# A change to a kernel

A Trainium2 kernel in raw Bass. Each change is traced through the code before it is run; then its result is given, and at the end why.

## The inputs

From the reference program:

~~~python
D_MODEL = 1024
BATCH = 1
SEQ = 4096
DEPTH = 1
DEC_BATCH = 1
DEC_SEQ = 64
PAST_LEN = 512
CHUNK = 64
GROUP_W = D_MODEL // 4
D_MIX = 4 * GROUP_W
N_SPLITS = 11
IN_COLS = N_SPLITS * GROUP_W
CONV_A_W = 3
CONV_B_W = 31
POOL_WINDOWS = (2, 4, 8, 16)
POOL_GROUPS = len(POOL_WINDOWS)
POOL_CH = GROUP_W // POOL_GROUPS
POOL_HIST = max(POOL_WINDOWS) - 1
N_MEM = 256
MEM_HEADS = 4
MEM_HEAD_DIM = GROUP_W // MEM_HEADS
EPS = 1e-6
kernel_name = 'hymba_conv_pool_memory_streaming_encoder'
_drawn_inputs = setup_inputs
def setup_inputs(seed: int = 0) -> dict:
    key = jax.random.key(seed)
    ks = jax.random.split(key, 24)
    f = jnp.float32
    nrm = lambda k, shape, scale: jax.random.normal(k, shape, f) * scale
    return {
        'x_prompt': nrm(ks[0], (BATCH, SEQ, D_MODEL), 1.0),
        'x_sample': nrm(ks[1], (DEC_BATCH, DEC_SEQ, D_MODEL), 1.0),
        'mem_prompt': nrm(ks[2], (BATCH, N_MEM, D_MODEL), 1.0),
        'state_conv_a': nrm(ks[3], (DEPTH, DEC_BATCH, CONV_A_W - 1, GROUP_W), 1.0),
        'state_conv_b': nrm(ks[4], (DEPTH, DEC_BATCH, CONV_B_W - 1, GROUP_W), 1.0),
        'state_pool': nrm(ks[5], (DEPTH, DEC_BATCH, POOL_HIST, GROUP_W), 1.0),
        'cache_mem_k': nrm(ks[6], (DEPTH, DEC_BATCH, N_MEM, MEM_HEADS, MEM_HEAD_DIM), 1.0),
        'cache_mem_v': nrm(ks[7], (DEPTH, DEC_BATCH, N_MEM, MEM_HEADS, MEM_HEAD_DIM), 1.0),
        'norm_g': 1.0 + nrm(ks[8], (DEPTH, D_MODEL), 0.05),
        'w_in': nrm(ks[9], (DEPTH, D_MODEL, IN_COLS), D_MODEL ** -0.5),
        'conv_a_w': nrm(ks[10], (DEPTH, CONV_A_W, GROUP_W), CONV_A_W ** -0.5),
        'conv_b_w': nrm(ks[11], (DEPTH, CONV_B_W, GROUP_W), CONV_B_W ** -0.5),
        'conv_b_bias': nrm(ks[12], (DEPTH, GROUP_W), 0.02),
        'ln_b_g': 1.0 + nrm(ks[13], (DEPTH, GROUP_W), 0.05),
        'ln_b_b': nrm(ks[14], (DEPTH, GROUP_W), 0.02),
        'pool_w': nrm(ks[15], (DEPTH, POOL_GROUPS, POOL_CH, POOL_CH), POOL_CH ** -0.5),
        'pool_bias': nrm(ks[16], (DEPTH, GROUP_W), 0.02),
        'pool_scale': 1.0 + nrm(ks[17], (DEPTH, GROUP_W), 0.1),
        'mem_norm_g': 1.0 + nrm(ks[18], (DEPTH, D_MODEL), 0.05),
        'w_mem_k': nrm(ks[19], (DEPTH, D_MODEL, GROUP_W), D_MODEL ** -0.5),
        'w_mem_v': nrm(ks[20], (DEPTH, D_MODEL, GROUP_W), D_MODEL ** -0.5),
        'w_out': nrm(ks[21], (DEPTH, D_MIX, D_MODEL), D_MIX ** -0.5),
        'final_norm_g': 1.0 + nrm(ks[22], (D_MODEL,), 0.05),
    }
def setup_inputs(seed=0):
    import zlib
    import numpy as np
    out = dict(_drawn_inputs(seed))
    spreads = {}
    factors = {'state_pool': 2.917,
     'conv_b_bias': 8.0,
     'ln_b_g': 5.349,
     'ln_b_b': 21.346,
     'pool_bias': 8.0,
     'state_conv_a': 2.729,
     'cache_mem_k': 3.6,
     'cache_mem_v': 2.778,
     'pool_scale': 3.488}
    for name, (base, spread) in spreads.items():
        noise = np.random.default_rng([zlib.crc32(name.encode()), seed]).standard_normal(out[name].shape)
        drawn = base * np.exp(spread * noise) if base else spread * noise
        out[name] = __import__('jax').numpy.asarray(drawn.astype(out[name].dtype))
    for name, factor in factors.items():
        out[name] = (out[name] * factor).astype(out[name].dtype)
    return out
~~~

## The kernel

This version passes the check below. Parts that the changes do not touch are left out, as marked.

~~~python
from contextlib import ExitStack
import concourse.bass as bass
from concourse import mybir
F32 = mybir.dt.float32
F32R = mybir.dt.float32r
F16 = mybir.dt.float16
BF16 = mybir.dt.bfloat16
I32 = mybir.dt.int32
ACT = mybir.ActivationFunctionType
ALU = mybir.AluOpType
AX = mybir.AxisListType
P = 128
D = 1024
KT = D // P
GW = 256
# ... lines 16 to 18 left out
SEQ, SAMPLE = 4096, 64
N = 256
CHUNKS = SEQ // N
LAST = CHUNKS - 1
TA, TB, HP = 3, 31, 15
HA, HB = TA - 1, TB - 1
HEADS, HD, NMEM = 4, 64, 256
PAIRS, MT = HEADS // 2, NMEM // P
WINDOWS = (2, 4, 8, 16)
EPS = 1e-6
HALF = 512
SPLIT = {"a_b": 0, "a_c": 1, "a_x": 2, "a_g": 3, "b_v": 4, "b_a": 5, "b_g": 6, "c_u": 7, "c_g": 8,
# ... lines 31 to 44 stand in the diff
PIECES = 2 * KT
# ... lines 46 to 51 left out
RSQRT = 4 + 2 * NEWTON
# ... lines 53 to 59 stand in the diff
                    final_norm_g, y_prompt, y_sample, new_a_p, new_b_p, new_c_p, new_k, new_v,
                    new_a_s, new_b_s, new_c_s):
    ctx = ExitStack()
    with ctx:
        def sb(name, shape, dt=F32):
            return ctx.enter_context(nc.sbuf_tensor(name, shape, dt))
        def sem(name):
            return ctx.enter_context(nc.semaphore(name))
# ... lines 68 to 73 left out
        h_hi = sb("h_hi", [P, KT, N], F16)
        h_lo = sb("h_lo", [P, KT, N], F16)
        y_hi = sb("y_hi", [P, KT, N], F32R)
        y_lo = sb("y_lo", [P, KT, N], F32R)
        xb = sb("xb", [P, D])
        ob = sb("ob", [P, 2, D])
# ... lines 80 to 97 left out
        sa = sb("sa", [P, CT, S2 + N])
# ... lines 99 to 104 stand in the diff
        pw_hi = sb("pw_hi", [P, CT, P], F32R)
        pw_lo = sb("pw_lo", [P, CT, P], F32R)
# ... lines 107 to 112 stand in the diff
        ones = sb("ones", [P, P])
# ... lines 114 to 129 left out
        U = [ctx.enter_context(nc.psum_tensor(f"u{b}", [P, HALF], F32)) for b in range(3)]
        sps = ctx.enter_context(nc.psum_tensor("sps", [P, 2, HALF], F32))
        qps = ctx.enter_context(nc.psum_tensor("qps", [P, 2, HALF], F32))
# ... lines 133 to 137 left out
            def at(self, i, k):
                return i * self.per + k
        def signal(name, per=1):
            return Signal(name, per)
        def needed(value):
            return type(value) is not int or value > 0
# ... lines 144 to 152 left out
        mn_hi, mn_lo, kw_hi, kw_lo, kvp, kv_ok, kv_in, ktp, kt_h, kt_l, v_h, v_l = (
            signal(n) for n in ("mn_hi", "mn_lo", "kw_hi", "kw_lo", "kvp", "kv_ok", "kv_in", "ktp",
                                "kt_h", "kt_l", "v_h", "v_l"))
        st_in, stp, st_ok, stored_st = (signal(n) for n in ("st_in", "stp", "st_ok", "stored_st"))
# ... lines 157 to 162 stand in the diff
        bn_s, ln_v, zt_ok, zs_ok, bg_ok, yb_ok = (
            signal("bn_s", 2), signal("ln_v", RSQRT + 2 * NEWTON), signal("zt_ok"),
            signal("zs_ok"), signal("bg_ok"), signal("yb_ok"))
# ... lines 166 to 176 left out
        r_ok, o_sq, o_v, o_ok = signal("r_ok", 4), signal("o_sq", 2), signal("o_v", RSQRT + 2 * NEWTON), signal("o_ok")
        def slot(i, name):
            if type(i) is int and i == 0:
# ... lines 180 to 188 stand in the diff
                   "x_g": (xg_ok, 1), "zb": (zs_ok, 1)}
        EMPTIED |= {f"w{g}": (wscl_ok, 3 * g + 1) for g in range(NG)}
        def emptied(i, name):
            if type(i) is int and i == 0:
                n = FIRST.index(name) - 3
# ... lines 194 to 211 stand in the diff
            return [(t, t * P, min(P, n - t * P)) for t in range((n + P - 1) // P)]
# ... lines 213 to 226 left out
        def _(sp):
# ... lines 228 to 248 left out
            sp.wait_ge(u_ready.sem, FIRST.index("t1") + 1)
# ... lines 250 to 264 left out
            sp.wait_ge(kw_lo.sem, KT)
            load_split(NG - 1)
            sp.wait_ge(kv_ok.sem, 2)
            for dst, off in ((new_k, 0), (new_v, GW)):
                sp.dma_start(dst[0, 0].rearrange("(t p) h d -> p t (h d)", p=P), kv[:, :, off:off + GW]).then_inc(kv_in.sem, 16)
            def store_states(k, outs):
                sp.wait_ge(st_ok.sem, 2 * k + 2)
                (a, b, c) = outs
# ... lines 273 to 279 stand in the diff
                    if not (type(i) is int and i == 0):
# ... lines 281 to 286 stand in the diff
                        sp.wait_ge(d_ok.sem, d_ok.at(i, 1))
                    elif q == 7:
                        sp.wait_ge(u_ready.sem, slot(i, "zb")[0])
                    elif q >= RAW or q < 4 and not (type(i) is int and i == 0):
                        sp.wait_ge(wo_lo_ok.sem, wo_lo_ok.at(i, q - RAW + 1))
                    half, k = q // KT, K_ORDER[q % KT]
                    sp.dma_start(raws[q % RAW], w_out_v[half, k]).then_inc(raw_in[q % RAW].sem, 16)
                    if type(i) is int and i == LAST and q == KT:
                        sp.wait_ge(y_lo_ok.sem, y_lo_ok.at(LAST, 4))
                        for src, off in ((cache_mem_k, 0), (cache_mem_v, GW)):
                            sp.dma_start(kv_s[:, :, off:off + GW], src[0, 0].rearrange("(t p) h d -> p t (h d)", p=P)).then_inc(kv_in.sem, 16)
# ... lines 298 to 310 stand in the diff
                for t, _, m in tiles(n):
                    sp.dma_start(y_here[t], ob[0:m, t, :]).then_inc(stored[t].sem, 16)
# ... lines 313 to 326 stand in the diff
            sp.wait_ge(stored[1].sem, stored[1].at(CHUNKS, 0))
        @block.tensor
        def _(pe):
            def three(out, a_hi, a_lo, b_hi, b_lo, first, last):
# ... lines 331 to 339 stand in the diff
                        pe.wait_ge(*free)
                    _, bank = slot(i, name)
                    for k in range(4):
                        c = (4 * h + k) * P
                        ins = nc.tensor.transpose(bank[:, k * P:k * P + m], rows[0:m, c:c + P], ident[0:m, 0:m])
                    ins.then_inc(u_ready.sem, 1)
            def weight_sums(g):
# ... lines 347 to 349 left out
                _, bank = slot(0, f"w{g}")
                nc.tensor.matmul(bank[:, 0:CT], ones[:, :], tiny[:, :], start=True, stop=False)
                pe.wait_ge(wsq_ok.sem, CT * (g + 1))
                nc.tensor.matmul(bank[:, 0:CT], ones[:, :], w_sq[:, CT * g:CT * g + CT], start=False,
                                 stop=True).then_inc(u_ready.sem, 1)
            def project(i, n, name):
                free = emptied(i, name)
                if free:
# ... lines 358 to 364 stand in the diff
                    for k in range(KT):
                        f = pos(name) + c
                        ins = three(bank[:, c * N:c * N + n], w_hi[:, f, k, :], w_lo[:, f, k, :],
                                    h_hi[:, k, 0:n], h_lo[:, k, 0:n], k == 0, k == KT - 1)
                ins.then_inc(u_ready.sem, 1)
# ... lines 370 to 412 left out
            def mix(i, n):
# ... lines 414 to 416 left out
                _, bank = slot(i, "mix")
# ... lines 418 to 424 left out
            def z_rows(i, n):
# ... lines 426 to 428 left out
                _, bank = slot(i, "zf")
# ... lines 430 to 434 left out
                ins.then_inc(u_ready.sem, 1)
            def z_back(i, n):
# ... lines 437 to 439 left out
                _, bank = slot(i, "zb")
                pe.wait_ge(zt_ok.sem, zt_ok.at(i, 1))
                for t, t0, m in tiles(n):
                    for c in range(CT):
# ... lines 444 to 450 stand in the diff
                else:
                    pe.wait_ge(pt_lo_ok.sem, pt_lo_ok.at(i, 4))
                for a in range(KT):
                    q = half * KT + a
                    if half == 0 and a % CT == 0:
                        pe.wait_ge(y_lo_ok.sem, y_lo_ok.at(i, a // CT + 1))
                    pe.wait_ge(wo_lo_ok.sem, wo_lo_ok.at(i, q + 1))
                    k, s = K_ORDER[a], q % WST
                    for t, t0, m in tiles(n):
                        ins = three(banks[0:m, t, :], y_hi[:, k, t0:t0 + m], y_lo[:, k, t0:t0 + m],
                                    wo_hi[:, s, :], wo_lo[:, s, :], a == 0, a == KT - 1)
# ... lines 462 to 469 stand in the diff
                else:
                    pe.wait_ge(kv_in.sem, 64)
                    pe.wait_ge(yx_ok.sem, yx_ok.at(LAST, 1))
# ... lines 473 to 477 left out
            def memory_transposes(t, rows):
                pe.wait_ge(x_scaled.sem, 2 + t + 1)
# ... lines 480 to 484 left out
            def memory_products():
                pe.wait_ge(mn_lo.sem, 4)
                for k in range(KT):
                    pe.wait_ge(kw_lo.sem, k + 1)
                    for t in range(MT):
# ... lines 490 to 496 stand in the diff
                    g = ORDER.index(name) + AHEAD
# ... lines 498 to 526 left out
                z_rows(i, n)
# ... lines 528 to 537 stand in the diff
                        ins = nc.tensor.transpose(sps[0:ln, b, off + c * P:off + (c + 1) * P],
# ... lines 539 to 546 stand in the diff
            pe.wait_ge(c_in.sem, 16 * 7)
# ... lines 548 to 559 stand in the diff
            for c in range(CT):
                nc.tensor.transpose(ops[:, c * P:c * P + HB], z[0:HB, 0, c * P:(c + 1) * P], ident[0:HB, 0:HB])
                nc.tensor.transpose(ops[:, c * P + 32:c * P + 32 + HP], z[0:HP, 1, c * P:(c + 1) * P], ident[0:HP, 0:HP])
                ins = nc.tensor.transpose(ops[:, c * P + 64:c * P + 64 + HA], yc[0:HA, 1, c * P:(c + 1) * P], ident[0:HA, 0:HA])
# ... lines 564 to 570 stand in the diff
        def _(act):
            def at(i, name):
                n, bank = slot(i, name)
                act.wait_ge(u_ready.sem, n)
                return bank[:, :].rearrange("p (c n) -> p c n", c=CT)
# ... lines 576 to 581 left out
            def squares(j, m, i=0, rows=xb, loaded=None):
                act.wait_ge(loaded or x_in.sem, 16 if loaded else 16 * (j - 3))
                if needed(j):
                    act.wait_ge(x_v.sem, RSQRT * j)
                if needed(o_sq.at(i, 0)):
# ... lines 587 to 598 stand in the diff
                    act.wait_ge(o_piece.sem, o_piece.at(i, q - WST + 1))
                nc.scalar.activation(wo_hi[:, q % WST, :], raws[q % RAW], ACT.Copy).then_inc(wo_hi_ok.sem, 1)
# ... lines 601 to 632 left out
            def probs_hi(i, n, p):
# ... lines 634 to 636 left out
                for h in range(2):
                    src = qps[:, h, :].rearrange("p (k n) -> p k n", k=MT)[:, :, 0:n]
# ... lines 639 to 642 left out
            def keys_values_hi(k):
# ... lines 644 to 650 left out
                for t in range(MT):
                    src = (kv, kv_s)[k][:, t, GW:2 * GW].rearrange("p (a h d) -> p a h d", a=PAIRS, h=2)
                    dst = v_hi[:, t].rearrange("p a (s d) -> p a s d", s=3)[:, :, 0::2, :]
# ... lines 654 to 660 left out
            def memory_hi(t):
                for h in range(2):
                    src = mem_t[2 * t + h].rearrange("p (k c) -> p k c", k=4)
                    act.wait_ge(mt_ready.sem, 2 * t + h + 1)
                    nc.scalar.activation(y_hi[:, 4 * h:4 * h + 4, t * P:(t + 1) * P], src, ACT.Copy).then_inc(mn_hi.sem, 1)
            def kw(k):
                b = k % 4
                act.wait_ge(kw_in[b].sem, 32 * (k // 4 + 1))
                if needed(k - WST + 1):
                    act.wait_ge(kvp.sem, k - WST + 1)
# ... lines 671 to 676 stand in the diff
                        if g + AHEAD + 1 < NG:
                            w_squares(g + AHEAD + 1)
                if needed(y_lo_ok.at(i, 0)):
# ... lines 680 to 684 left out
                if first:
                    memory_hi(0)
                    memory_hi(1)
# ... lines 688 to 695 stand in the diff
                    for k in range(4, KT):
                        kw(k)
                    act.wait_ge(pw_in.sem, 64)
                    nc.scalar.activation(pw_hi[:, :, :], ya[:, 0, :].rearrange("p (c m) -> p c m", c=CT), ACT.Copy).then_inc(pw_ok.sem, 1)
                    act.wait_ge(kvp.sem, KT)
                    nc.scalar.activation(kv[:, :, :], sps[:, :, :], ACT.Copy).then_inc(kv_ok.sem, 2)
# ... lines 702 to 709 left out
# ... lines 710 to 721 stand in the diff
# ... lines 722 to 727 left out
# ... lines 728 to 733 stand in the diff
# ... lines 734 to 738 left out
                u = at(i, "zb")
                for c in range(CT):
# ... lines 741 to 757 stand in the diff
                    act.wait_ge(o_v.sem, o_v.at(i, 0))
                for t, _, m in tiles(n):
# ... lines 760 to 766 stand in the diff
                    states_ok(i - LAST)
            squares(0, P, rows=ob[:, 0], loaded=first_in[0].sem)
            act.wait_ge(gx_in.sem, 16)
            nc.scalar.activation(junkw[:, 0, :], gx[:, :], ACT.Square, accum_out=G_SQ).then_inc(gsq_ok.sem, 1)
# ... lines 771 to 779 stand in the diff
            squares(2, P, loaded=first_in[2].sem)
            w_squares(2)
# ... lines 782 to 793 stand in the diff
            def at(i, name):
                n, bank = slot(i, name)
                dve.wait_ge(u_ready.sem, n)
                return bank[:, :].rearrange("p (c n) -> p c n", c=CT)
# ... lines 798 to 815 left out
            def rows_rms(j, m):
                dve.wait_ge(x_sq.sem, j + 1)
                if needed(j):
                    dve.wait_ge(x_scaled.sem, j)
                rsqrt(x_v, 0, RSQRT * j, X_SQ[0:m, 0:1], X_V[0:m, 0:1], X_SH[0:m, 0:1], X_Y[0:m, 0:1], 1.0 / D)
            def rows_scale(j, m, gain=gx, rows=xb):
# ... lines 822 to 834 stand in the diff
                                        wo_hi[:, q % WST, :].bitcast(F32), ALU.subtract).then_inc(wo_lo_ok.sem, 1)
# ... lines 836 to 845 left out
            def w_scale(g):
                n, bank = slot(0, f"w{g}")
# ... lines 848 to 865 left out
            def taps(i, n, k0, k1):
                for k in range(k0, k1):
                    for c in range(CT):
                        w = cst[:, c, R_BW + k:R_BW + k + 1]
                        if k == 0:
                            ins = nc.vector.tensor_scalar(z[:, c, 0:n], glu[:, c, k:k + n], w,
                                                          cst[:, c, R_BIAS:R_BIAS + 1], ALU.mult, ALU.add)
                        else:
                            dve.wait_ge(conv_step.sem, conv_step.at(i, 2 * (k - 1) + c + 1))
                            ins = nc.vector.scalar_tensor_tensor(z[:, c, 0:n], glu[:, c, k:k + n], w, z[:, c, 0:n],
                                                                 ALU.mult, ALU.add)
                        ins.then_inc(conv_step.sem, 1)
# ... lines 878 to 897 left out
            def probs_lo(i, n, p):
                for h in range(2):
                    dve.wait_ge(pt_hi_ok.sem, pt_hi_ok.at(i, 2 * p + h + 1))
                    src = qps[:, h, :].rearrange("p (k n) -> p k n", k=MT)[:, :, 0:n]
                    nc.vector.tensor_tensor(pt_lo[:, h, :, 0:n], src, pt_hi[:, h, :, 0:n].bitcast(F32), ALU.subtract).then_inc(pt_lo_ok.sem, 1)
            def memory_lo(t):
                for h in range(2):
                    dve.wait_ge(mn_hi.sem, 2 * t + h + 1)
                    src = mem_t[2 * t + h].rearrange("p (k c) -> p k c", k=4)
                    o = (slice(None), slice(4 * h, 4 * h + 4), slice(t * P, (t + 1) * P))
                    nc.vector.tensor_tensor(y_lo[o], src, y_hi[o].bitcast(F32), ALU.subtract).then_inc(mn_lo.sem, 1)
            def kw(k):
                b = k % 4
                dve.wait_ge(kw_hi.sem, k + 1)
                nc.vector.tensor_tensor(wo_lo[:, k % WST, :], raw[:, b, :],
                                        wo_hi[:, k % WST, :].bitcast(F32), ALU.subtract).then_inc(kw_lo.sem, 1)
# ... lines 914 to 919 stand in the diff
# ... lines 920 to 943 left out
# ... lines 944 to 951 stand in the diff
# ... lines 952 to 957 left out
                if first:
# ... lines 959 to 962 left out
                    nc.vector.tensor_tensor(pw_lo[:, :, :], ya[:, 0, :].rearrange("p (c m) -> p c m", c=CT),
                                            pw_hi[:, :, :].bitcast(F32), ALU.subtract).then_inc(pw_ok.sem, 1)
                    prepare(3)
                    keys_values_lo(0)
                    taps(i, n, 10, 11)
# ... lines 968 to 975 stand in the diff
                    normalise(i - 1, N)
                prepare(4)
# ... lines 978 to 983 stand in the diff
                if needed(yc_ok.at(i, 0)):
# ... lines 985 to 1020 left out
                for c in range(CT):
                    f = pos("a_b") + c
                    dve.wait_ge(conv_a.sem, conv_a.at(i, 2 * (TA - 1) + c + 1))
                    nc.vector.scalar_tensor_tensor(ya[:, c, 0:n], u[:, c, 0:n], inv[:, f:f + 1],
# ... lines 1025 to 1031 stand in the diff
                    dve.wait_ge(zt_ok.sem, zt_ok.at(i, 0))
                n_zf, bank = slot(i, "zf")
                dve.wait_ge(u_ready.sem, n_zf)
                for t, _, m in tiles(n):
# ... lines 1036 to 1057 left out
                                        gate[:, 2, :, 0:n], ALU.mult).then_inc(yx_ok.sem, 1)
# ... lines 1059 to 1078 stand in the diff
                dve.wait_ge(o_sq.sem, o_sq.at(i, nt))
                if needed(o_ok.at(i, 0)):
# ... lines 1081 to 1096 left out
            def keys_values_lo(k):
# ... lines 1098 to 1101 left out
                for t in range(MT):
                    src = (kv, kv_s)[k][:, t, GW:2 * GW].rearrange("p (a h d) -> p a h d", a=PAIRS, h=2)
# ... lines 1104 to 1122 left out
            rows_rms(0, P)
            gain_scale()
# ... lines 1125 to 1133 stand in the diff
            nc.vector.tensor_tensor(pbs[:, :], cst[:, :, R_PB], cst[:, :, R_PS], ALU.mult).then_inc(consts_ok.sem, 1)
            rows_rms(2, P)
            dve.wait_ge(gm_in.sem, 16)
            rows_scale(2, P, gm)
            w_low(1)
# ... lines 1139 to 1150 stand in the diff
                nc.vector.tensor_copy(cu[:, c, 0:HP], ops[:, c * P + 32:c * P + 32 + HP])
                ins = nc.vector.tensor_copy(va[:, c, 0:HA], ops[:, c * P + 64:c * P + 64 + HA])
            ins.then_inc(hist_ok.sem, 3)
            dve.wait_ge(hist_ok.sem, hist_ok.at(CHUNKS, 3))
# ... lines 1155 to 1158 left out
        def _(pool):
# ... lines 1160 to 1163 left out
            def chunk(i, n):
                first = type(i) is int and i == 0
                pool.wait_ge(cu_ok.sem, cu_ok.at(i, 1))
                if needed(zs_ok.at(i, 0)):
                    pool.wait_ge(zs_ok.sem, zs_ok.at(i, 0))
                nc.gpsimd.tensor_tensor(sa[:, :, 0:S2 + n], cu[:, :, 1:HP + n], cu[:, :, 0:HP + n - 1], ALU.add).then_inc(win_ok.sem, 1)
                pool.wait_ge(win_ok.sem, win_ok.at(i, 1))
                nc.gpsimd.tensor_tensor(sb_[:, :, 0:S4 + n], sa[:, :, 2:S2 + n], sa[:, :, 0:S2 + n - 2], ALU.add).then_inc(win_ok.sem, 1)
                pool.wait_ge(win_ok.sem, win_ok.at(i, 2))
                nc.gpsimd.tensor_tensor(sa[:, 1, 6:S2 + n], sb_[:, 1, 4:S4 + n], sb_[:, 1, 0:S4 + n - 4], ALU.add).then_inc(win_ok.sem, 1)
                pool.wait_ge(win_ok.sem, win_ok.at(i, 3))
                r = slice(HD, P)
                last = nc.gpsimd.tensor_tensor(sb_[r, 1, S4:S4 + n], sa[r, 1, S2:S2 + n], sa[r, 1, S2 - 8:S2 + n - 8], ALU.add)
                if first:
                    last.then_inc(ramp_s.sem, 1)
                    pool.wait_ge(ramp_s.sem, 5)
                    nc.gpsimd.tensor_tensor(sa[0:HD, :, S2:S2 + 16], sa[0:HD, :, S2:S2 + 16], ramp[0:HD], ALU.mult)
                    last = nc.gpsimd.tensor_tensor(sb_[r, :, S4:S4 + 16], sb_[r, :, S4:S4 + 16], ramp[r], ALU.mult)
                last.then_inc(win_ok.sem, 1)
                pool.wait_ge(win_ok.sem, win_ok.at(i, 4))
                y_low(i, n, 0, ya[:, :, 0:n], 0)
                pool.wait_ge(cg_ok.sem, cg_ok.at(i, 1))
                pool.wait_ge(mix_ok.sem, mix_ok.at(i, 1))
                nc.gpsimd.tensor_tensor(yc[:, :, 0:n], yc[:, :, 0:n], gate[:, 1, :, 0:n], ALU.mult).then_inc(yc_ok.sem, 1)
                pool.wait_ge(yc_ok.sem, yc_ok.at(i, 1))
                y_low(i, n, 4, yc[:, :, 0:n], 1)
                y_low(i, n, 6, gate[:, 2, :, 0:n], 2)
                y_low(i, n, 2, z[:, :, 0:n], 3)
# ... lines 1192 to 1220 left out
    for k, shape in enumerate(_OUTS):
# ... lines 1222 to 1225 left out
~~~

## The check

Each version is built for the chip and then run in the instruction-level simulator with its race detector on. The run must end, and the outputs must be finite and agree with the reference within bounds. A version can fail by a data race, a semaphore race, a deadlock, NaN or inf, wrong values, a read of memory that it has not written, or a refusal by the build. The simulator fills memory that was never written with NaN and refuses most reads of bytes that still belong to an earlier tile.

## Change 1, to the kernel above

~~~diff
--- before.py
+++ after.py
@@ -31,14 +31,14 @@
          "x_q": 9, "x_g": 10}
 ORDER = ["b_a", "b_v", "x_q", "c_u", "a_c", "a_x", "a_b", "a_g", "b_g", "c_g", "x_g"]
 SLOTS = ["b_a", "b_v", "x_q", "c_u", "a_c", "a_x", "a_b", "a_g", "mix", "b_g", "zf", "c_g", "x_g",
-         "zb", "t0", "t1", "t2", "t3"]
+         "zb"]
 AHEAD = 3
 FIRST = ["t0", "t1", "t2", "t3", "w0", "w1"]
 for _n, _g in enumerate(ORDER):
     FIRST += {"b_g": ["mix"], "c_g": ["zf"]}.get(_g, []) + [_g]
     FIRST += [f"w{AHEAD - 1}"] if _n == 0 else []
     FIRST += [f"w{_n + AHEAD}"] if _n + AHEAD < NG else []
-FIRST += ["zb", "n0", "n1", "n2", "n3"]
+FIRST += ["zb"]
 NFIRST = len(FIRST)
 Y_ORDER = [0, 4, 6, 2]
 K_ORDER = [k + c for k in Y_ORDER for c in range(CT)]
@@ -53,7 +53,7 @@
 EXP_MASK = 0x7F800000
 G_TOP, W_TOP, INV_SHIFT = 200 << 23, 205 << 23, 24 << 23
 TINY = 2.0 ** -86
-SCRATCH = 1024
+SCRATCH = 512
 def encoder_program(nc, x_prompt, x_sample, mem_prompt, state_conv_a, state_conv_b, state_pool,
                     cache_mem_k, cache_mem_v, norm_g, w_in, conv_a_w, conv_b_w, conv_b_bias, ln_b_g,
                     ln_b_b, pool_w, pool_bias, pool_scale, mem_norm_g, w_mem_k, w_mem_v, w_out,
@@ -99,6 +99,7 @@
         sb_ = sb("sb4", [P, CT, S4 + N])
         zt = sa[:, :, :].rearrange("p a b -> p (a b)")[:, 0:2 * GW].rearrange("p (t c) -> p t c", t=2)
         junk = sb("junk", [P, D], BF16)
+        row16 = sb("row16", [P, 2, D], F16)
         raws = [raw[:, b, :] for b in range(4)] + [kv[:, b, :] for b in range(MT)] + [
             win[:, :, :].rearrange("p a b -> p (a b)")[:, 0:HALF] for win in (sb_, sa)]
         kv_s = gate[:, 0:MT, :, :].rearrange("p b c n -> p b (c n)")
@@ -107,6 +108,7 @@
         gf = sb("gf", [P, D])
         gx = sb("gx", [P, D])
         gm = sb("gm", [P, D])
+        row16s = [row16, gm[:, :].bitcast(F16).rearrange("p (s d) -> p s d", s=2)]
         junkw = sb("junkw", [P, 2, D], BF16)
         iramp = sb("iramp", [P, CT, 16], I32)
         ident = sb("ident", [P, P])
@@ -157,6 +159,8 @@
         x_in = signal("x_in", 32)
         x_sq, x_v, x_scaled = signal("x_sq", 2), signal("x_v", 2 * RSQRT), signal("x_scaled", 2)
         h_hi_ok, h_lo_ok = signal("h_hi_ok", 4), signal("h_lo_ok", 4)
+        row_hi_ok, row_lo_ok = signal("row_hi_ok", 2), signal("row_lo_ok", 2)
+        rows_in = [signal(f"rows_in{t}", 32) for t in range(2)]
         u_ready = signal("u_ready", len(SLOTS))
         s_ready, pt_ready, pv_ready, o_piece = signal("s_ready", 2), signal("pt_ready", 2), signal("pv_ready", 2), signal("o_piece", PIECES)
         hist_ok, sig_ok, glu_ok, conv_step = signal("hist_ok", 3), signal("sig_ok"), signal("glu_ok"), signal("conv_step", 2 * TB)
@@ -180,9 +184,7 @@
                 n = FIRST.index(name)
                 return n + 1, U[n % 3]
             k = SLOTS.index(name)
-            if type(i) is int and i == CHUNKS:
-                return NFIRST + len(SLOTS) * (CHUNKS - 1) - 2 + k + 1, U[(NFIRST - 2 + k) % 3]
-            return (i - 1) * len(SLOTS) + NFIRST + k + 1, U[(NFIRST + k) % 3]
+            return (i - 1) * len(SLOTS) + NFIRST + k + 1, U[(NFIRST + 1 + k) % 3]
         EMPTIED = {"b_a": (sig_ok, 1), "b_v": (glu_ok, 1), "x_q": (q_lo, 1), "c_u": (cu_ok, 1),
                    "a_c": (ac_ok, 1), "a_x": (va_ok, 1), "a_b": (conv_a, 4 * CT), "a_g": (ag_ok, 1),
                    "mix": (mix_ok, 1), "b_g": (bg_ok, 1), "zf": (zt_ok, 1), "c_g": (cg_ok, 1),
@@ -194,18 +196,11 @@
                 if n < 0:
                     return None
                 name, j = FIRST[n], 0
-                if name[0] == "n":
-                    name, j = "t" + name[1], 1
             else:
                 k = SLOTS.index(name)
-                order = SLOTS[:-2] if type(i) is int and i == CHUNKS else SLOTS
-                if k >= 3:
-                    name, j = SLOTS[k - 3], i + (SLOTS[k - 3] in ("t0", "t1", "t2", "t3"))
-                else:
-                    name = order[k - 3]
-                    j = i if name[0] == "t" else i - 1
+                name, j = (SLOTS[k - 3], i) if k >= 3 else (("x_g", "zb", "c_g")[k], i - 1)
             if name[0] == "t" and name[1:].isdigit():
-                return h_lo_ok.sem, h_lo_ok.at(j, int(name[1]) + 1)
+                return h_lo_ok.sem, int(name[1]) + 1
             s, c = EMPTIED[name]
             return s.sem, s.at(j, c)
         def tiles(n):
@@ -273,7 +268,15 @@
                 sp.dma_start(b[0, 0], ya[0:HB, 0, :]).then_inc(stored_st.sem, 16)
                 sp.dma_start(c[0, 0], ya[0:HP, 1, :]).then_inc(stored_st.sem, 16)
                 sp.dma_start(a[0, 0], yc[0:HA, 0, :]).then_inc(stored_st.sem, 16)
-            def sync_chunk(i, n, x_here, y_here, x_next, x_after):
+            def rows_across(i, rows):
+                if rows:
+                    sp.wait_ge(u_ready.sem, slot(i, "x_g")[0])
+                for t, m in enumerate(rows):
+                    sp.wait_ge(row_lo_ok.sem, row_lo_ok.at(i, t + 1))
+                    for half, dst in enumerate((h_hi, h_lo)):
+                        sp.dma_start(dst[:, :, t * P:t * P + m], row16s[t][0:m, half, :],
+                                     transpose=True).then_inc(rows_in[t].sem, 16)
+            def sync_chunk(i, n, x_here, y_here, x_next, x_after, rows):
                 if type(i) is int and i == 0:
                     sp.wait_ge(wlo_ok.sem, FT)
                 for t, _, m in tiles(n):
@@ -281,6 +284,9 @@
                         sp.wait_ge(stored[t].sem, stored[t].at(i, 0))
                     sp.dma_start(ob[0:m, t, :], x_here[t]).then_inc(res_in[t].sem, 16)
                 for q in range(PIECES):
+                    if q == 4 and x_next is not None:
+                        sp.wait_ge(row_lo_ok.sem, row_lo_ok.at(i, 1))
+                        sp.dma_start(xb[:, :], x_next).then_inc(x_in.sem, 16)
                     if q == 4:
                         sp.wait_ge(pt_ready.sem, pt_ready.at(i, 2))
                     elif q == 6:
@@ -298,13 +304,10 @@
                         sp.dma_start(z[0:HB, 0, :], state_conv_b[0, 0]).then_inc(st_in.sem, 16)
                         sp.dma_start(z[0:HP, 1, :], state_pool[0, 0]).then_inc(st_in.sem, 16)
                         sp.dma_start(yc[0:HA, 1, :], state_conv_a[0, 0]).then_inc(st_in.sem, 16)
-                    if q == 8 and x_next is not None:
-                        v = NFIRST - 2 if type(i) is int and i == 0 else i * len(SLOTS) + NFIRST - 2
-                        sp.wait_ge(u_ready.sem, v)
-                        sp.dma_start(xb[:, :], x_next).then_inc(x_in.sem, 16)
-                if x_after is not None:
-                    sp.wait_ge(u_ready.sem, i * len(SLOTS) + NFIRST)
-                    sp.dma_start(xb[0:x_after.shape[0], :], x_after).then_inc(x_in.sem, 16)
+                    if q == 9:
+                        rows_across(i, rows)
+                        if x_after is not None:
+                            sp.dma_start(xb[0:x_after.shape[0], :], x_after).then_inc(x_in.sem, 16)
                 if type(i) is int and i >= LAST:
                     store_states(i - LAST, ((new_a_p, new_b_p, new_c_p), (new_a_s, new_b_s, new_c_s))[i - LAST])
                 sp.wait_ge(o_ok.sem, o_ok.at(i, 1))
@@ -313,14 +316,15 @@
             def prompt_chunk(i, here, nxt, after):
                 sync_chunk(i, N, [x_prompt[0, bass.ds(h, P), :] for h in here], [y_prompt[0, bass.ds(h, P), :] for h in here],
                            x_prompt[0, bass.ds(nxt, P), :] if nxt is not None else None,
-                           x_prompt[0, bass.ds(after, P), :] if after is not None else x_sample[0] if nxt is not None else None)
+                           x_prompt[0, bass.ds(after, P), :] if after is not None else x_sample[0] if nxt is not None else None,
+                           [P, P] if nxt is not None else [SAMPLE])
             prompt_chunk(0, [0, P], N + P, 2 * N)
             with sp.Fori(1, LAST - 1) as i:
                 h0, h1, nx, af = (sp.snap(i * N + t) for t in (0, P, N + P, 2 * N))
                 prompt_chunk(i, [h0, h1], nx, af)
             prompt_chunk(LAST - 1, [(LAST - 1) * N, (LAST - 1) * N + P], LAST * N + P, None)
             prompt_chunk(LAST, [LAST * N, LAST * N + P], None, None)
-            sync_chunk(CHUNKS, SAMPLE, [x_sample[0, :, :]], [y_sample[0, :, :]], None, None)
+            sync_chunk(CHUNKS, SAMPLE, [x_sample[0, :, :]], [y_sample[0, :, :]], None, None, [])
             sp.wait_ge(stored_st.sem, 96)
             sp.wait_ge(kv_in.sem, 64)
             sp.wait_ge(stored[0].sem, stored[0].at(CHUNKS + 1, 0))
@@ -331,9 +335,9 @@
                 nc.tensor.matmul(out, a_hi, b_hi, start=first, stop=False)
                 nc.tensor.matmul(out, a_hi, b_lo, start=False, stop=False)
                 return nc.tensor.matmul(out, a_lo, b_hi, start=False, stop=last)
-            def transposes(i, names, j, rows=xb):
-                m = j[1]
-                pe.wait_ge(x_scaled.sem, j[0] + 1)
+            def transposes(names, j, rows):
+                i, m = 0, P
+                pe.wait_ge(x_scaled.sem, j + 1)
                 for h, name in enumerate(names):
                     free = emptied(i, name)
                     if free:
@@ -358,7 +362,11 @@
                     pe.wait_ge(*free)
                 _, bank = slot(i, name)
                 if name == ORDER[0]:
-                    pe.wait_ge(h_lo_ok.sem, h_lo_ok.at(i, 4 if n == N else 2))
+                    if type(i) is int and i == 0:
+                        pe.wait_ge(h_lo_ok.sem, 4)
+                    else:
+                        for t, _, _ in tiles(n):
+                            pe.wait_ge(rows_in[t].sem, rows_in[t].at(i, 0))
                 for c in range(CT):
                     if type(i) is int and i == 0:
                         pe.wait_ge(wlo_ok.sem, pos(name) + c + 1)
@@ -444,7 +452,7 @@
                         ins = nc.tensor.transpose(bank[:, c * N + t0:c * N + t0 + m],
                                                   zt[0:m, t, c * P:(c + 1) * P], ident[0:m, 0:m])
                 ins.then_inc(u_ready.sem, 1)
-            def out_half(i, n, half, nxt=None):
+            def out_half(i, n, half):
                 banks = sps if half == 0 else qps
                 if half == 0:
                     pe.wait_ge(exp_ok.sem, exp_ok.at(i, 4 if n == N else 2))
@@ -462,8 +470,6 @@
                     ins.then_inc(o_piece.sem, 1)
                     if half == 1 and a == 5 and type(i) is int and i == LAST:
                         keys_t(1)
-                    if nxt and a == 5:
-                        transposes(i, *nxt)
             def keys_t(k):
                 if k == 0:
                     pe.wait_ge(kv_ok.sem, 2)
@@ -490,7 +496,7 @@
                         ins = three(sps[:, t, :], y_hi[:, k, t * P:(t + 1) * P], y_lo[:, k, t * P:(t + 1) * P],
                                     wo_hi[:, k % WST, :], wo_lo[:, k % WST, :], k == 0, k == KT - 1)
                     ins.then_inc(kvp.sem, 1)
-            def chunk(i, n, nxt):
+            def chunk(i, n):
                 first = type(i) is int and i == 0
                 def prj(name):
                     project(i, n, name)
@@ -528,10 +534,8 @@
                 prj("c_g")
                 prj("x_g")
                 z_back(i, n)
-                if nxt:
-                    transposes(i, *nxt[0])
                 out_half(i, n, 0)
-                out_half(i, n, 1, nxt[1] if len(nxt) > 1 else None)
+                out_half(i, n, 1)
             def states_out(n):
                 for src, ln, b, off in ((glu, HB, 0, 0), (cu, HP, 0, GW), (va, HA, 1, 0)):
                     for c in range(CT):
@@ -539,8 +543,8 @@
                                                   src[:, c, n:n + ln], ident[:, :])
                 ins.then_inc(stp.sem, 1)
             pe.wait_ge(ident_ok.sem, 2)
-            transposes(0, ("t0", "t1"), (0, P), ob[:, 0])
-            transposes(0, ("t2", "t3"), (1, P), ob[:, 1])
+            transposes(("t0", "t1"), 0, ob[:, 0])
+            transposes(("t2", "t3"), 1, ob[:, 1])
             pe.wait_ge(tiny_ok.sem, 1)
             weight_sums(0)
             weight_sums(1)
@@ -548,12 +552,10 @@
             for c in range(CT):
                 ins = nc.tensor.transpose(ops[:, c * NR:(c + 1) * NR], z[0:NR, 0, c * P:(c + 1) * P], ident[0:NR, 0:NR])
             ins.then_inc(ctr.sem, 1)
-            def next_tiles(i, names=("t0", "t1", "t2", "t3")):
-                return [(names[0:2], (2 * i + 4, P)), (names[2:4], (2 * i + 5, P))]
-            chunk(0, N, next_tiles(0, ("n0", "n1", "n2", "n3")))
+            chunk(0, N)
             with pe.Fori(1, LAST) as i:
-                chunk(i, N, next_tiles(i))
-            chunk(LAST, N, [(("t0", "t1"), (2 * LAST + 4, SAMPLE))])
+                chunk(i, N)
+            chunk(LAST, N)
             states_out(N)
             pe.wait_ge(kt_l.sem, 2)
             pe.wait_ge(st_in.sem, 48)
@@ -564,7 +566,7 @@
             ins.then_inc(stp.sem, 1)
             pe.wait_ge(v_l.sem, 2)
             pe.wait_ge(hist_ok.sem, hist_ok.at(CHUNKS, 3))
-            chunk(CHUNKS, SAMPLE, [])
+            chunk(CHUNKS, SAMPLE)
             pe.wait_ge(r_ok.sem, r_ok.at(CHUNKS, 2))
             states_out(SAMPLE)
         @block.scalar
@@ -587,12 +589,17 @@
                     act.wait_ge(o_sq.sem, o_sq.at(i, 0))
                 nc.scalar.activation(junk[0:m, :], rows[0:m, :], ACT.Square,
                                      accum_out=X_SQ[0:m, 0:1]).then_inc(x_sq.sem, 1)
-            def rows_hi(i, names, j, t, m):
+            def rows_hi(names, t):
                 for h, name in enumerate(names):
-                    n, bank = slot(i, name)
+                    n, bank = slot(0, name)
                     act.wait_ge(u_ready.sem, n)
-                    src = bank[:, :].rearrange("p (k c) -> p k c", k=4)[:, :, 0:m]
-                    nc.scalar.activation(h_hi[:, 4 * h:4 * h + 4, t * P:t * P + m], src, ACT.Copy).then_inc(h_hi_ok.sem, 1)
+                    src = bank[:, :].rearrange("p (k c) -> p k c", k=4)
+                    nc.scalar.activation(h_hi[:, 4 * h:4 * h + 4, t * P:(t + 1) * P], src, ACT.Copy).then_inc(h_hi_ok.sem, 1)
+            def row_hi(i, j, t, m):
+                act.wait_ge(x_scaled.sem, j + 1)
+                if needed(rows_in[t].at(i, 0)):
+                    act.wait_ge(rows_in[t].sem, rows_in[t].at(i, 0))
+                nc.scalar.activation(row16s[t][0:m, 0, :], xb[0:m, :], ACT.Copy).then_inc(row_hi_ok.sem, 1)
             def piece_hi(i, q):
                 act.wait_ge(raw_in[q % RAW].sem, raw_in[q % RAW].at(i, 16 * (q // RAW + 1)))
                 if needed(o_piece.at(i, q - WST + 1)):
@@ -671,6 +678,7 @@
                 nc.scalar.activation(wo_hi[:, k % WST, :], raw[:, b, :], ACT.Copy).then_inc(kw_hi.sem, 1)
             def chunk(i, n, nxt):
                 first = type(i) is int and i == 0
+                row0, row1 = (nxt + [None, None])[0:2]
                 def prepare(g):
                     if first:
                         w_high(g + AHEAD - 1)
@@ -688,8 +696,8 @@
                     for k in range(4):
                         kw(k)
                 prepare(1)
-                if nxt:
-                    squares(nxt[0][1], nxt[0][3], i)
+                if row0:
+                    squares(row0[0], row0[2], i)
                 scaled_out(i, n, "x_q", dq_hi[:, :, 0:n], ACT.Copy, q_hi)
                 prepare(2)
                 if first:
@@ -710,12 +718,16 @@
                 scaled_out(i, n, "a_c", gate[:, 1, :, 0:n], ACT.Copy, ac_ok)
                 prepare(4)
                 probs_hi(i, n, 0)
+                if row0:
+                    row_hi(i, *row0)
                 exps(i, n, 1)
                 prepare(5)
                 act.wait_ge(d_ok.sem, d_ok.at(i, 1))
                 act.wait_ge(s_ready.sem, s_ready.at(i, 2))
                 nc.scalar.activation(dq_hi[:, :, 0:n], yc[:, :, 0:n], ACT.Copy).then_inc(d_hi.sem, 1)
                 prepare(6)
+                if row1:
+                    squares(row1[0], row1[2], i)
                 probs_hi(i, n, 1)
                 scaled_out(i, n, "a_g", gate[:, 2, :, 0:n], ACT.Silu, ag_ok)
                 prepare(7)
@@ -728,6 +740,8 @@
                 ins.then_inc(mix_ok.sem, 1)
                 act.wait_ge(glu_ok.sem, glu_ok.at(i, 1))
                 scaled_out(i, n, "b_g", gate[:, 0, :, 0:n], ACT.Silu, bg_ok)
+                if row1:
+                    row_hi(i, *row1)
                 y_high(i, n, 0, ya[:, :, 0:n], ya_ok)
                 act.wait_ge(va_ok.sem, va_ok.at(i, 1))
                 scaled_out(i, n, "c_g", gate[:, 1, :, 0:n], ACT.Silu, cg_ok)
@@ -741,17 +755,11 @@
                     ins = nc.scalar.activation(z[:, c, 0:n], u[:, c, 0:n], ACT.Silu,
                                                scale=cst[:, c, R_LNG:R_LNG + 1], bias=cst[:, c, R_LNB:R_LNB + 1])
                 ins.then_inc(zs_ok.sem, 1)
-                if nxt:
-                    rows_hi(i, nxt[0][0], *nxt[0][1:])
                 y_high(i, n, 2, z[:, :, 0:n], yb_ok)
                 for q in range(WST, PIECES):
                     piece_hi(i, q)
-                    if q == KT + 1 and len(nxt) > 1:
-                        squares(nxt[1][1], nxt[1][3], i)
                     if type(i) is int and i == LAST and q == PIECES - 1:
                         keys_values_hi(1)
-                    if q == KT + 7 and len(nxt) > 1:
-                        rows_hi(i, nxt[1][0], *nxt[1][1:])
                 nt = len(tiles(n))
                 act.wait_ge(r_ok.sem, r_ok.at(i, 2 * nt))
                 if needed(o_v.at(i, 0)):
@@ -760,7 +768,7 @@
                     if needed(o_sq.at(i, t)):
                         act.wait_ge(o_sq.sem, o_sq.at(i, t))
                     if nxt:
-                        act.wait_ge(x_sq.sem, nxt[-1][1] + 1)
+                        act.wait_ge(x_sq.sem, nxt[-1][0] + 1)
                     nc.scalar.activation(junk[0:m, :], ob[0:m, t, :], ACT.Square,
                                          accum_out=O_SQ[0:m, t:t + 1]).then_inc(o_sq.sem, 1)
                 if type(i) is int and i >= LAST:
@@ -771,9 +779,9 @@
             squares(1, P, rows=ob[:, 1], loaded=first_in[1].sem)
             act.wait_ge(gsq_ok.sem, 1)
             w_squares(0)
-            rows_hi(0, ("t0", "t1"), 0, 0, P)
+            rows_hi(("t0", "t1"), 0)
             w_squares(1)
-            rows_hi(0, ("t2", "t3"), 1, 1, P)
+            rows_hi(("t2", "t3"), 1)
             w_high(0)
             act.wait_ge(ctr.sem, 1)
             nc.scalar.activation(cst[:, :, :], ops[:, 0:CT * NR].rearrange("p (c r) -> p c r", c=CT), ACT.Copy).then_inc(cev.sem, 1)
@@ -782,12 +790,12 @@
             squares(3, P, rows=ob[:, 0], loaded=first_in[3].sem)
             w_high(1)
             w_squares(3)
-            def next_tiles(i, names=("t0", "t1", "t2", "t3")):
-                return [(names[0:2], 2 * i + 4, 0, P), (names[2:4], 2 * i + 5, 1, P)]
-            chunk(0, N, next_tiles(0, ("n0", "n1", "n2", "n3")))
+            def next_tiles(i):
+                return [(2 * i + 4, 0, P), (2 * i + 5, 1, P)]
+            chunk(0, N, next_tiles(0))
             with act.Fori(1, LAST) as i:
                 chunk(i, N, next_tiles(i))
-            chunk(LAST, N, [(("t0", "t1"), 2 * LAST + 4, 0, SAMPLE)])
+            chunk(LAST, N, [(2 * LAST + 4, 0, SAMPLE)])
             chunk(CHUNKS, SAMPLE, [])
         @block.vector
         def _(dve):
@@ -822,13 +830,17 @@
                 dve.wait_ge(x_v.sem, RSQRT * (j + 1))
                 nc.vector.scalar_tensor_tensor(rows[0:m, :], rows[0:m, :], X_Y[0:m, 0:1], gain[0:m, :],
                                                ALU.mult, ALU.mult).then_inc(x_scaled.sem, 1)
-            def rows_lo(i, names, hi_base, t, m):
+            def rows_lo(names, t):
                 for h, name in enumerate(names):
-                    n, bank = slot(i, name)
-                    dve.wait_ge(h_hi_ok.sem, hi_base + h + 1)
-                    src = bank[:, :].rearrange("p (k c) -> p k c", k=4)[:, :, 0:m]
-                    o = (slice(None), slice(4 * h, 4 * h + 4), slice(t * P, t * P + m))
+                    _, bank = slot(0, name)
+                    dve.wait_ge(h_hi_ok.sem, 2 * t + h + 1)
+                    src = bank[:, :].rearrange("p (k c) -> p k c", k=4)
+                    o = (slice(None), slice(4 * h, 4 * h + 4), slice(t * P, (t + 1) * P))
                     nc.vector.tensor_tensor(h_lo[o], src, h_hi[o], ALU.subtract).then_inc(h_lo_ok.sem, 1)
+            def row_lo(i, j, t, m):
+                dve.wait_ge(row_hi_ok.sem, row_hi_ok.at(i, t + 1))
+                nc.vector.tensor_tensor(row16s[t][0:m, 1, :], xb[0:m, :], row16s[t][0:m, 0, :],
+                                        ALU.subtract).then_inc(row_lo_ok.sem, 1)
             def piece_lo(i, q):
                 dve.wait_ge(wo_hi_ok.sem, wo_hi_ok.at(i, q + 1))
                 nc.vector.tensor_tensor(wo_lo[:, q % WST, :], raws[q % RAW],
@@ -914,6 +926,7 @@
             def chunk(i, n, nxt):
                 first = type(i) is int and i == 0
                 nt = len(tiles(n))
+                row0, row1 = (nxt + [None, None])[0:2]
                 def prepare(g):
                     if first:
                         w_low(g + AHEAD - 1)
@@ -944,8 +957,8 @@
                 dve.wait_ge(glu_ok.sem, glu_ok.at(i, 1))
                 if needed(y_lo_ok.at(i, 0)):
                     dve.wait_ge(y_lo_ok.sem, y_lo_ok.at(i, 0))
-                if nxt:
-                    rows_rms(nxt[0][0], nxt[0][2])
+                if row0:
+                    rows_rms(row0[0], row0[2])
                 taps(i, n, 0, 6)
                 dve.wait_ge(q_hi.sem, q_hi.at(i, 1))
                 u = at(i, "x_q")
@@ -968,8 +981,8 @@
                 else:
                     taps(i, n, 6, 11)
                 softmax_max(i, n, 0)
-                if nxt:
-                    rows_scale(nxt[0][0], nxt[0][2])
+                if row0:
+                    rows_scale(row0[0], row0[2])
                 taps(i, n, 11, 12)
                 softmax_norm(i, n, 0)
                 if not nxt:
@@ -978,6 +991,8 @@
                 taps(i, n, 12, 18)
                 probs_lo(i, n, 0)
                 softmax_max(i, n, 1)
+                if row0:
+                    row_lo(i, *row0)
                 taps(i, n, 18, 20)
                 softmax_norm(i, n, 1)
                 dve.wait_ge(win_ok.sem, win_ok.at(i, 4))
@@ -1025,7 +1040,14 @@
                                                    ya[:, c, 0:n], ALU.mult, ALU.mult).then_inc(conv_a.sem, 1)
                 prepare(6)
                 probs_lo(i, n, 1)
-                taps(i, n, 23, TB)
+                if row1:
+                    rows_rms(row1[0], row1[2])
+                taps(i, n, 23, 26)
+                if row1:
+                    rows_scale(row1[0], row1[2])
+                taps(i, n, 26, TB)
+                if row1:
+                    row_lo(i, *row1)
                 prepare(7)
                 prepare(8)
                 if needed(zt_ok.at(i, 0)):
@@ -1059,20 +1081,12 @@
                 dve.wait_ge(zs_ok.sem, zs_ok.at(i, 1))
                 dve.wait_ge(bg_ok.sem, bg_ok.at(i, 1))
                 nc.vector.tensor_tensor(z[:, :, 0:n], z[:, :, 0:n], gate[:, 0, :, 0:n], ALU.mult).then_inc(yb_ok.sem, 1)
-                if nxt:
-                    rows_lo(i, nxt[0][4], nxt[0][1], 0, nxt[0][2])
                 for q in range(WST, PIECES):
                     piece_lo(i, q)
-                    if q == KT + 2 and len(nxt) > 1:
-                        rows_rms(nxt[1][0], nxt[1][2])
-                    if q == KT + 5 and len(nxt) > 1:
-                        rows_scale(nxt[1][0], nxt[1][2])
                     if q == KT + 3:
                         add_half(i, n, 0)
                     if type(i) is int and i == LAST and q == PIECES - 1:
                         keys_values_lo(1)
-                    if q == KT + 7 and len(nxt) > 1:
-                        rows_lo(i, nxt[1][4], nxt[1][1], 1, nxt[1][2])
                 add_half(i, n, 1)
             def normalise(i, n):
                 nt, m0 = len(tiles(n)), min(n, P)
@@ -1125,9 +1139,9 @@
             rows_scale(0, P, gx, ob[:, 0])
             rows_rms(1, P)
             rows_scale(1, P, gx, ob[:, 1])
-            rows_lo(0, ("t0", "t1"), 0, 0, P)
+            rows_lo(("t0", "t1"), 0)
             w_scale(0)
-            rows_lo(0, ("t2", "t3"), 2, 1, P)
+            rows_lo(("t2", "t3"), 1)
             w_low(0)
             w_scale(1)
             dve.wait_ge(cev.sem, 1)
@@ -1139,12 +1153,12 @@
             rows_rms(3, P)
             rows_scale(3, P, gm, ob[:, 0])
             w_scale(2)
-            def next_tiles(i, names=("t0", "t1", "t2", "t3")):
-                return [(2 * i + 4, 4 * i + 4, P, 0, names[0:2]), (2 * i + 5, 4 * i + 6, P, 1, names[2:4])]
-            chunk(0, N, next_tiles(0, ("n0", "n1", "n2", "n3")))
+            def next_tiles(i):
+                return [(2 * i + 4, 0, P), (2 * i + 5, 1, P)]
+            chunk(0, N, next_tiles(0))
             with dve.Fori(1, LAST) as i:
                 chunk(i, N, next_tiles(i))
-            chunk(LAST, N, [(2 * LAST + 4, 4 * LAST + 4, SAMPLE, 0, ("t0", "t1"))])
+            chunk(LAST, N, [(2 * LAST + 4, 0, SAMPLE)])
             dve.wait_ge(stp.sem, 2)
             for c in range(CT):
                 nc.vector.tensor_copy(glu[:, c, 0:HB], ops[:, c * P:c * P + HB])
~~~

### Trace

1. Hunks in diff order.
 - `SLOTS` drops `t0..t3` (18 to 14) and `FIRST` drops `n0..n3`; this touches `u_ready` and the banks of `U`.
 - `SCRATCH` goes from 1024 to 512.
 - `row16` is added, [128, 2, 1024] F16. `row16s[1]` is an F16 view of `gm`.
 - New semaphores: `row_hi_ok`, `row_lo_ok` (2 each) and `rows_in[0..1]` (32 each).
 - `slot` and `emptied` get new bank and predecessor arithmetic.
 - sync: `rows_across` is added with DMA transposes into `h_hi`/`h_lo`. The `x_next` load moves from q == 8 to q == 4, and `x_after` moves to q == 9.
 - tensor: next-chunk transposes are removed, and `project` waits on `rows_in`.
 - scalar: `squares(row1)` and `row_hi` move into the middle of the chunk.
 - vector: `rows_rms`, `rows_scale` and `row_lo` for row1 move to before `prepare(7)`.

2. Slots and banks. `FIRST` has 4 `t` names, 11 `w` names, 11 projections, `mix`, `zf` and `zb`: 29 entries. Its tail is `c_g` 26 (U[2]), `x_g` 27 (U[0]), `zb` 28 (U[1]). For chunk 1, `U[(NFIRST + 1 + k) % 3]` gives `b_a` U[0], `b_v` U[1], `x_q` U[2]. The tuple `("x_g", "zb", "c_g")[k]` names the users of those same banks. Within a chunk `SLOTS[k - 3]` shares the bank. In a later chunk `c_g` has k = 11, bank (30+11)%3 = 2; `x_g` has 0; `zb` has 1. The same mapping holds from chunk to chunk, including chunk 16. The counts `(i - 1) * 14 + 29 + k + 1` continue from 29. This closes.

3. Is `gm` still needed when `row16s[1]` is written? Its printed reads are vector `rows_scale(2, P, gm)` and `rows_scale(3, P, gm, ob[:, 0])`, which raise `x_scaled` to 4. The first write of `row16s[1]` is `row_hi(0, 5, 1, P)`, which waits `x_scaled` >= 6. Closed by `act.wait_ge(x_scaled.sem, j + 1)`.

4. `xb` reuse. The `x_next` load waits `row_lo_ok.at(i, 1)`. `row_lo` reads `xb` after `row_hi` has, since it waits on `row_hi_ok`, and `row_hi` waits for `rows_scale`. So the load is ordered after all users of row0. The `x_after` load comes after `rows_across`, which waits `row_lo_ok.at(i, 2)` when there are two rows. Ordered.

5. `h_hi`/`h_lo` are overwritten after `u_ready` reaches the `x_g` slot, the last projection to read them. `project` waits for 32 per `rows_in[t]` per chunk, two DMAs of 16. Both halves are issued from the sync queue, so only one transposing stream exists and no two can be in flight together, which is what the Trainium skill's DMA page warns against. The data is 2-byte, the destination is SBUF, and row counts 128 and 64 are multiples of 16. Whether the builder takes the three-dimensional destination in this form is not shown.

6. Who supplies `xb` for row1 of chunk 0, and what does that load wait for? Row1 is j = 2*0 + 5 = 5. Scalar `squares(5, P, 0)` executes `act.wait_ge(loaded or x_in.sem, 16 if loaded else 16 * (j - 3))`, so `x_in` >= 32. The j = 4 load accounts for the first 16. The second is `sp.dma_start(xb[:, :], x_next).then_inc(x_in.sem, 16)` at q == 4 of `sync_chunk(0, ...)`. That load first needs `row_lo_ok` >= 1, which is row0 work and reachable.

7. What stands before q == 4 on the sync queue? `sync_chunk` starts with `if type(i) is int and i == 0: sp.wait_ge(wlo_ok.sem, FT)`. The tensor side gives the unit of `wlo_ok`: `pe.wait_ge(wlo_ok.sem, pos(name) + c + 1)`, one per column tile, 11 names times 2. The line defining `FT` is left out. A full set of column tiles is 2816/128 = 22, the range that `w_hi[:, f, k, :]` is indexed over. So the wait asks for all eleven groups to be split.

8. When are the last groups split? Vector `prepare(g)` calls `w_low(g + AHEAD - 1)`, which is `w_low(g + 2)`. `prepare(6)` does group 8, `prepare(7)` group 9, `prepare(8)` group 10. Scalar `prepare(g)` calls `w_high(g + 2)` in the same way.
 The new vector order is `prepare(6)`, `probs_lo(i, n, 1)`, `rows_rms(row1[0], row1[2])`, taps, `rows_scale`, taps, `row_lo(i, *row1)`, `prepare(7)`, `prepare(8)`.
 The new scalar order is `prepare(6)`, `squares(row1[0], row1[2], i)`, `probs_hi(i, n, 1)`, `a_g`, `prepare(7)`.

9. Values by hand for chunk 0. After `prepare(6)` groups 0 to 8 are split, so `wlo_ok` can reach 18. Vector `rows_rms(5, P)` waits `x_sq` >= 6. `x_sq` 6 comes from scalar `squares(5)`, which waits `x_in` >= 32. `x_in` stands at 16, because sync waits for `wlo_ok` >= 22. `wlo_ok` 19 to 22 need `w_low(9)` and `w_low(10)`, which stand behind `rows_rms(5)` on vector, and `w_high(9)` and `w_high(10)`, which stand behind `squares(5)` on scalar. The circle is closed: sync to vector/scalar, back to sync.

10. Could something break it? A hidden early load raising `x_in` to 32 would have to put row1 in `xb` before row0 was consumed, and the x_next argument `N + P` is loaded only in `sync_chunk`. A hidden `wlo_ok` producer on another engine would still need the high parts of groups 9 and 10, which scalar has not made. Before the change, row1's `squares` came at q == KT + 1 = 9, long after `prepare(8)`, so the `FT` wait at the start of sync's chunk 0 did no harm. A smaller `FT` would open the circle, but 18 or less does not fit the per-tile count.

11. Later chunks for comparison: at i >= 1 the `wlo_ok` wait is absent. Pieces 0 to 3 wait on the previous chunk's `wo_lo_ok`, and q == 4 on row0's `row_lo`, which precedes row1 on vector. No circle there; the fault belongs to chunk 0 alone.

12. Space: `row16` adds 4096 bytes per partition. The full total and the use of `SCRATCH` are left out, so no sum can be formed; that remains a lesser risk, with the transpose operand form.

13. Weighing: banks, `gm`, `xb` and `h_hi`/`h_lo` reuse all close. The wait cycle in chunk 0 does not depend on schedule: sync needs `wlo_ok` 22, while vector and scalar hold groups 9 and 10 behind a row that sync has not loaded. The forecast is a deadlock in the first chunk, unless the build refuses the kernel first over space or the transpose form.

Verdict before the run: it deadlocks (chance of passing: 4 in 100).

### Result

The version deadlocked.

~~~text
DeadlockException: Deadlock detected!
simulate(): machine quiescent with 32 timeline(s) still parked — deadlock:
  core 0 I-1047: parked on SemWait { wait: SyncWait { sync_type: semaphore, id: 200, ant_name: Some("pt_lo_ok"), wait_mode: sem_ge_imm, wait_value: Some(4), wait_reg: None }, receive_overhead_ns: 29 }
  core 0 I-121: parked on SemWait { wait: SyncWait { sync_type: semaphore, id: 134, ant_name: Some("wlo_ok"), wait_mode: sem_ge_imm, wait_value: Some(22), wait_reg: None }, receive_overhead_ns: 0 }
  core 0 I-3826: parked on SemWait { wait: SyncWait { sync_type: semaphore, id: 155, ant_name: Some("x_in"), wait_mode: sem_ge_imm, wait_value: Some(32), wait_reg: None }, receive_overhead_ns: 4 }
  core 0 I-4874: parked on SemWait { wait: SyncWait { sync_type: semaphore, id: 199, ant_name: Some("pt_hi_ok"), wait_mode: sem_ge_imm, wait_value: Some(3), wait_reg: None }, receive_overhead_ns: 7 }
~~~

## Trying a fix

Step 9: sync parks on `wlo_ok` 22, scalar's `squares(5)` on `x_in` 32; vector parks earlier, at `pt_hi_ok` 3, and tensor likely behind it on `pt_lo_ok` 4. Load `xb` before `FT`, sparing staging's guard; `row_lo` also moves behind `prepare(8)`, as scalar's `w_high(10)` likely needs `w_scale(10)`.

~~~diff
--- before.py
+++ after.py
@@ -279,4 +279,6 @@
             def sync_chunk(i, n, x_here, y_here, x_next, x_after, rows):
                 if type(i) is int and i == 0:
+                    sp.wait_ge(row_lo_ok.sem, row_lo_ok.at(0, 1))
+                    sp.dma_start(xb[:, :], x_next).then_inc(x_in.sem, 16)
                     sp.wait_ge(wlo_ok.sem, FT)
                 for t, _, m in tiles(n):
@@ -285,5 +287,5 @@
                     sp.dma_start(ob[0:m, t, :], x_here[t]).then_inc(res_in[t].sem, 16)
                 for q in range(PIECES):
-                    if q == 4 and x_next is not None:
+                    if q == 4 and x_next is not None and not (type(i) is int and i == 0):
                         sp.wait_ge(row_lo_ok.sem, row_lo_ok.at(i, 1))
                         sp.dma_start(xb[:, :], x_next).then_inc(x_in.sem, 16)
@@ -1047,8 +1049,8 @@
                     rows_scale(row1[0], row1[2])
                 taps(i, n, 26, TB)
+                prepare(7)
+                prepare(8)
                 if row1:
                     row_lo(i, *row1)
-                prepare(7)
-                prepare(8)
                 if needed(zt_ok.at(i, 0)):
                     dve.wait_ge(zt_ok.sem, zt_ok.at(i, 0))
~~~

In chunk 0 the second `xb` load now needs only `row_lo_ok` 1, which vector reaches before `prepare(6)`, so `x_in` reaches 32 and groups 9 and 10 can follow. `x_in` still gets one increment of 16 per load. Moving `row_lo` keeps it before the `zf` wait, which tensor serves after `b_g`. The remaining risks are waits in left-out lines and the layout or race tracking of the transposes. Chance of passing: 77 in 100.

The patched version passed the check.

The patched version passes, so it reached the end in the simulator; it was not run on a chip. The first two edits cure the printed circle and keep the `FT` wait. What that wait guards is a guess at left-out lines. Moving `row_lo` behind `prepare(8)` rests on the left-out `w_high` and was not tested alone, so its need is not proven. In chunk 0 that row's low half now waits for the last weight groups.

## Why change 1 failed

The rule comes from the code: each queue stops at its unmet wait, so producers that stand behind one another's waits never run. Before the change, scalar and vector reached the second row only after `prepare(8)`, which kept the `FT` wait harmless. A chip would hang too; the Trainium skill's page on debugging hangs lists an unsatisfiable set of semaphore waits as a cause.

The trace in hindsight. The forecast was right, and step 9 decided it. Step 7 inferred 22 while the line defining `FT` was left out; the message prints 22. Step 9 followed vector to `rows_rms(5)`, but the run stops it one call earlier, in `probs_lo(i, n, 1)`; the circle through scalar is the same. Its 18 for `wlo_ok` and 16 for `x_in` rest on left-out lines. The trace did not test `row_lo` standing before `prepare(7)`, which the patched version also reorders. The doubts of steps 5 and 12 are settled for build and simulator: the failing version was built, and the patched version keeps `row16` and the transposes and passes.

To carry over. When a consumer of a load moves earlier in a chunk, list every wait ahead of that load on its issuing queue, the first-chunk-only ones included, and check that their producers do not stand behind the moved consumer, directly or through a wait on another queue.
